# Gate phase reworked: row finishing and the sum of squares moved to GpSimd, with new instruction orders on all five engines

A Trainium2 kernel in raw Bass, reviewed for correctness before it was run.

## The reference

~~~python
import math
import jax, jax.numpy as jnp
from jax import lax
import numpy as np
D_MODEL = 2048
BATCH = 1
SEQ = 512
DEPTH = 1
S5_WIDTH = D_MODEL // 4
S5_GROUP = 16
S5_GROUPS = S5_WIDTH // S5_GROUP
S5_STATE = 64
S5_DT_MIN = 1e-3
S5_DT_MAX = 1e-1
POOL_WIDTH = D_MODEL // 4
POOL_WINDOWS = (2, 4, 8, 16)
POOL_NGROUPS = len(POOL_WINDOWS)
POOL_GROUP = POOL_WIDTH // POOL_NGROUPS
GLA_HEADS = 4
GLA_V_WIDTH = D_MODEL // 2
GLA_K_WIDTH = GLA_V_WIDTH // 2
GLA_DK = GLA_K_WIDTH // GLA_HEADS
GLA_DV = GLA_V_WIDTH // GLA_HEADS
GLA_GATE_RANK = 16
GLA_TAU = 16.0
GLA_CHUNK = 64
MIX_WIDTH = S5_WIDTH + POOL_WIDTH + GLA_V_WIDTH
IN_SPLITS = (S5_WIDTH, POOL_WIDTH, GLA_K_WIDTH, GLA_K_WIDTH, GLA_V_WIDTH, GLA_GATE_RANK, GLA_V_WIDTH)
IN_WIDTH = sum(IN_SPLITS)
D_FF = 5632
CONV_WIDTH = 3
PLE_DIM = 256
EPS = 1e-6
kernel_name = "hymba_s5_pool_gla_hybrid"
def rmsnorm(x, w):
    xf = x.astype(jnp.float32)
    y = xf * lax.rsqrt(jnp.mean(xf * xf, axis=-1, keepdims=True) + EPS) * w.astype(jnp.float32)
    return y.astype(x.dtype)
def _linear_recurrence_op(e1, e2):
    a1, b1 = e1
    a2, b2 = e2
    return a1 * a2, a2 * b1 + b2
def s5_mixer(u, a_re, a_im, log_dt, b_re, b_im, c_re, c_im, d_skip, w_glu, b_glu):
    bsz, L, _ = u.shape
    uf = u.astype(jnp.float32).reshape(bsz, L, S5_GROUPS, S5_GROUP)
    A = lax.complex(a_re.astype(jnp.float32), a_im.astype(jnp.float32))
    dt = jnp.exp(log_dt.astype(jnp.float32))[:, None]
    A_bar = jnp.exp(A * dt)
    Bm = lax.complex(b_re.astype(jnp.float32), b_im.astype(jnp.float32))
    B_bar = ((A_bar - 1.0) / A)[..., None] * Bm
    Bu = jnp.einsum('blgc,gnc->blgn', uf.astype(jnp.complex64), B_bar)
    a = jnp.broadcast_to(A_bar, Bu.shape)
    _, states = lax.associative_scan(_linear_recurrence_op, (a, Bu), axis=1)
    Cm = lax.complex(c_re.astype(jnp.float32), c_im.astype(jnp.float32))
    y = jnp.einsum('blgn,gcn->blgc', states, Cm).real
    y = y + d_skip.astype(jnp.float32).reshape(S5_GROUPS, S5_GROUP) * uf
    y = jax.nn.gelu(y.reshape(bsz, L, S5_WIDTH))
    glu = jax.nn.sigmoid(y @ w_glu.astype(jnp.float32) + b_glu.astype(jnp.float32))
    return (y * glu).astype(u.dtype)
def pool_mixer(z, w_pool, pool_scale):
    bsz, L, _ = z.shape
    zf = z.astype(jnp.float32).reshape(bsz, L, POOL_NGROUPS, POOL_GROUP)
    csum = lax.cumsum(zf, axis=1)
    cpad = jnp.pad(csum, ((0, 0), (1, 0), (0, 0), (0, 0)))
    pos = jnp.arange(1, L + 1, dtype=jnp.float32)[None, :, None]
    outs = []
    for gi, w in enumerate(POOL_WINDOWS):
        hi = cpad[:, 1:, gi]
        lo = jnp.pad(cpad[:, :L + 1 - w, gi], ((0, 0), (w - 1, 0), (0, 0)))
        count = jnp.minimum(pos, float(w))
        outs.append((hi - lo) / count)
    pooled = jnp.stack(outs, axis=2) - zf
    mixed = jnp.einsum('blgc,gcd->blgd', pooled, w_pool.astype(jnp.float32))
    mixed = mixed.reshape(bsz, L, POOL_WIDTH) * pool_scale.astype(jnp.float32)
    return mixed.astype(z.dtype)
def gla_chunked(q, k, v, g):
    bsz, L, H, dk = q.shape
    dv = v.shape[-1]
    n = L // GLA_CHUNK
    def to_chunks(t):
        return t.reshape(bsz, n, GLA_CHUNK, H, t.shape[-1]).transpose(0, 3, 1, 2, 4)
    q, k, v, g = to_chunks(q) * (dk ** -0.5), to_chunks(k), to_chunks(v), to_chunks(g)
    b = jnp.cumsum(g, axis=3)
    b_last = b[:, :, :, -1:, :]
    q_dec = q * jnp.exp(b)
    k_dec = k * jnp.exp(-b)
    scores = jnp.einsum('bhntd,bhnsd->bhnts', q_dec, k_dec)
    causal = jnp.tril(jnp.ones((GLA_CHUNK, GLA_CHUNK), dtype=bool))
    scores = jnp.where(causal, scores, 0.0)
    o_intra = jnp.einsum('bhnts,bhnsv->bhntv', scores, v)
    kv_chunk = jnp.einsum('bhnsd,bhnsv->bhndv', k * jnp.exp(b_last - b), v)
    chunk_decay = jnp.exp(b_last[:, :, :, 0, :])
    def step(S, inp):
        dec, kv_n = inp
        return dec[..., None] * S + kv_n, S
    S0 = jnp.zeros((bsz, H, dk, dv), dtype=jnp.float32)
    _, S_prev = lax.scan(step, S0, (chunk_decay.transpose(2, 0, 1, 3), kv_chunk.transpose(2, 0, 1, 3, 4)))
    S_prev = S_prev.transpose(1, 2, 0, 3, 4)
    o_inter = jnp.einsum('bhntd,bhndv->bhntv', q_dec, S_prev)
    o = o_intra + o_inter
    return o.transpose(0, 2, 3, 1, 4).reshape(bsz, L, H, dv)
def gla_mixer(q, k, v, g_lr, r, w_a2, b_a, norm_w):
    bsz, L, _ = q.shape
    f32 = jnp.float32
    qh = q.astype(f32).reshape(bsz, L, GLA_HEADS, GLA_DK)
    kh = k.astype(f32).reshape(bsz, L, GLA_HEADS, GLA_DK)
    vh = v.astype(f32).reshape(bsz, L, GLA_HEADS, GLA_DV)
    logit = g_lr.astype(f32) @ w_a2.astype(f32) + b_a.astype(f32)
    log_alpha = (jax.nn.log_sigmoid(logit) / GLA_TAU).reshape(bsz, L, GLA_HEADS, GLA_DK)
    o = gla_chunked(qh, kh, vh, log_alpha)
    o = rmsnorm(o, norm_w).reshape(bsz, L, GLA_V_WIDTH)
    return (o * jax.nn.silu(r.astype(f32))).astype(q.dtype)
def conv_glu_ffn(a, w_up, conv_w, conv_b, w_down):
    L = a.shape[1]
    up = a @ w_up
    gate, val = up[..., :D_FF], up[..., D_FF:]
    gp = jnp.pad(gate, ((0, 0), (CONV_WIDTH - 1, 0), (0, 0)))
    gc = conv_b
    for j in range(CONV_WIDTH):
        gc = gc + gp[:, j:j + L] * conv_w[j]
    return (jax.nn.silu(gc) * val) @ w_down
def setup_inputs(seed: int = 0) -> dict:
    key = jax.random.key(seed)
    ks = jax.random.split(key, 32)
    f32 = jnp.float32
    def nrm(k, shape, scale):
        return jax.random.normal(k, shape, f32) * scale
    def gain(k, shape):
        return 1.0 + 0.02 * jax.random.normal(k, shape, f32)
    n_idx = jnp.arange(S5_STATE, dtype=f32)
    a_re = -0.5 + 0.01 * jax.random.normal(ks[4], (DEPTH, S5_GROUPS, S5_STATE), f32)
    a_im = math.pi * n_idx + 0.01 * jax.random.normal(ks[5], (DEPTH, S5_GROUPS, S5_STATE), f32)
    log_dt = jax.random.uniform(ks[6], (DEPTH, S5_GROUPS), f32, math.log(S5_DT_MIN), math.log(S5_DT_MAX))
    return {
        "x": nrm(ks[0], (BATCH, SEQ, D_MODEL), 1.0),
        "p": nrm(ks[1], (DEPTH, BATCH, SEQ, PLE_DIM), 1.0),
        "norm_mix_w": gain(ks[2], (DEPTH, D_MODEL)),
        "w_in": nrm(ks[3], (DEPTH, D_MODEL, IN_WIDTH), D_MODEL ** -0.5),
        "s5_a_re": a_re,
        "s5_a_im": a_im,
        "s5_log_dt": log_dt,
        "s5_b_re": nrm(ks[7], (DEPTH, S5_GROUPS, S5_STATE, S5_GROUP), (2 * S5_GROUP) ** -0.5),
        "s5_b_im": nrm(ks[8], (DEPTH, S5_GROUPS, S5_STATE, S5_GROUP), (2 * S5_GROUP) ** -0.5),
        "s5_c_re": nrm(ks[9], (DEPTH, S5_GROUPS, S5_GROUP, S5_STATE), S5_STATE ** -0.5),
        "s5_c_im": nrm(ks[10], (DEPTH, S5_GROUPS, S5_GROUP, S5_STATE), S5_STATE ** -0.5),
        "s5_d": nrm(ks[11], (DEPTH, S5_WIDTH), 1.0),
        "s5_w_glu": nrm(ks[12], (DEPTH, S5_WIDTH, S5_WIDTH), S5_WIDTH ** -0.5),
        "s5_b_glu": nrm(ks[13], (DEPTH, S5_WIDTH), 0.02),
        "pool_w": nrm(ks[14], (DEPTH, POOL_NGROUPS, POOL_GROUP, POOL_GROUP), POOL_GROUP ** -0.5),
        "pool_scale": gain(ks[15], (DEPTH, POOL_WIDTH)),
        "gla_w_a2": nrm(ks[16], (DEPTH, GLA_GATE_RANK, GLA_K_WIDTH), GLA_GATE_RANK ** -0.5),
        "gla_b_a": nrm(ks[17], (DEPTH, GLA_K_WIDTH), 0.1),
        "gla_norm_w": gain(ks[18], (DEPTH, GLA_DV)),
        "w_out": nrm(ks[19], (DEPTH, MIX_WIDTH, D_MODEL), MIX_WIDTH ** -0.5),
        "norm_ffn_w": gain(ks[20], (DEPTH, D_MODEL)),
        "w_up": nrm(ks[21], (DEPTH, D_MODEL, 2 * D_FF), D_MODEL ** -0.5),
        "conv_w": nrm(ks[22], (DEPTH, CONV_WIDTH, D_FF), CONV_WIDTH ** -0.5),
        "conv_b": nrm(ks[23], (DEPTH, D_FF), 0.02),
        "w_down": nrm(ks[24], (DEPTH, D_FF, D_MODEL), D_FF ** -0.5),
        "norm_ple_w": gain(ks[25], (DEPTH, D_MODEL)),
        "w_ple": nrm(ks[26], (DEPTH, PLE_DIM, D_MODEL), PLE_DIM ** -0.5),
        "w_pg": nrm(ks[27], (DEPTH, D_MODEL, D_MODEL), D_MODEL ** -0.5),
        "final_norm_w": gain(ks[28], (D_MODEL,)),
    }
def reference(x, p, norm_mix_w, w_in, s5_a_re, s5_a_im, s5_log_dt, s5_b_re, s5_b_im, s5_c_re, s5_c_im,
              s5_d, s5_w_glu, s5_b_glu, pool_w, pool_scale, gla_w_a2, gla_b_a, gla_norm_w, w_out,
              norm_ffn_w, w_up, conv_w, conv_b, w_down, norm_ple_w, w_ple, w_pg, final_norm_w):
    h = x
    split_at = list(np.cumsum(IN_SPLITS)[:-1])
    for i in range(DEPTH):
        a = rmsnorm(h, norm_mix_w[i])
        z = a @ w_in[i]
        u_s5, z_pool, q, k, v, g_lr, r = jnp.split(z, split_at, axis=-1)
        y_s5 = s5_mixer(u_s5, s5_a_re[i], s5_a_im[i], s5_log_dt[i], s5_b_re[i], s5_b_im[i],
                        s5_c_re[i], s5_c_im[i], s5_d[i], s5_w_glu[i], s5_b_glu[i])
        y_pool = pool_mixer(z_pool, pool_w[i], pool_scale[i])
        y_gla = gla_mixer(q, k, v, g_lr, r, gla_w_a2[i], gla_b_a[i], gla_norm_w[i])
        mixed = jnp.concatenate([y_s5, y_pool, y_gla], axis=-1)
        h = h + (mixed @ w_out[i]).astype(h.dtype)
        f = conv_glu_ffn(rmsnorm(h, norm_ffn_w[i]), w_up[i], conv_w[i], conv_b[i], w_down[i])
        h = h + f.astype(h.dtype)
        gate = jax.nn.sigmoid(rmsnorm(h, norm_ple_w[i]) @ w_pg[i])
        h = h + ((p[i] @ w_ple[i]) * gate).astype(h.dtype)
    return rmsnorm(h, final_norm_w)
_drawn_inputs = setup_inputs
def setup_inputs(seed=0):
    import zlib
    import numpy as np
    out = dict(_drawn_inputs(seed))
    spreads = {}
    factors = {'norm_mix_w': 3.201,
     's5_a_re': 64.0,
     's5_a_im': 32.92,
     's5_log_dt': 33.576,
     's5_b_re': 46.44,
     's5_b_im': 45.712,
     's5_c_re': 46.304,
     's5_c_im': 46.232,
     's5_b_glu': 200.0,
     'pool_scale': 80.459,
     'gla_b_a': 3.683,
     'gla_norm_w': 72.27,
     'norm_ffn_w': 13.673,
     'conv_b': 19.309,
     'norm_ple_w': 200.0,
     'final_norm_w': 20.312,
     'w_pg': 22.2,
     'p': 8.0,
     's5_d': 3.597,
     's5_w_glu': 6.246,
     'w_ple': 8.0}
    for name, (base, spread) in spreads.items():
        noise = np.random.default_rng([zlib.crc32(name.encode()), seed]).standard_normal(out[name].shape)
        drawn = base * np.exp(spread * noise) if base else spread * noise
        out[name] = __import__('jax').numpy.asarray(drawn.astype(out[name].dtype))
    for name, factor in factors.items():
        out[name] = (out[name] * factor).astype(out[name].dtype)
    return out
~~~

## The kernel before

This version passed the check below.

Parts that the change does not touch are left out, as marked.

~~~python
from contextlib import ExitStack, contextmanager
import math
import concourse.bass as bass
from concourse import mybir
P = 128
SEQ = 512
D = 2048
KT = D // P
D_FF = 5632
FT = D_FF // P
QUARTERS = 4
QT = FT // QUARTERS
PLE_KT = 2
EPS = 1e-6
X_GROUPS = [0, 2, 4, 6, 8, 12, 16]
FIRST_CHUNKS = 4
CHUNK_OF = {0: 0, 1: 1, 3: 2, 4: 3}
WARM = 20
WARM_GATE = 10
WARM_ROOT = 9
POOL_OUT = 5
OUT_ORDER = [6, 7, 8, 0, 9, 10, 1, 11, 12, 2, 13, 15, 3, 14, 4]
PLE_SLOTS = 6
PLE_BANKS = [3, 4, 5, 6, 7, 0, 1] * 2 + [3, 0]
S5_TILES = 4
PAIRS = 16
STATES = 64
POOL_TILES = 4
HEADS = 4
CHUNK = 64
CHUNKS = SEQ // CHUNK
SPANS = SEQ // P
COPIES = 3
DV = 256
RANK = 16
N_U, N_Q, N_K, N_G, N_V, N_POOL, N_R = 0, 4, 8, 12, 13, 21, 25
IN_TILES = 33
V_SLOTS = 4
V_BANKS = [[4, 5, 1, 0], [2, 3, 6, 7]]
OUT0 = IN_TILES
STD0 = OUT0 + KT
STD_PAIRS = 4
DOWN0 = STD0 + 2 * STD_PAIRS
DOWN_END = DOWN0 + QUARTERS * KT
PLE0 = DOWN_END
PG0 = PLE0 + 2
PLE_PER = KT // 2
FAST = FT - STD_PAIRS
PRODUCTS = 7
FAST_UNROLL = 4
FAST_LOOPS = 9
HALF_T = SEQ // 2
HALF_K = KT // 2
RING = 4
BLOCK = HALF_K * P
A11, S3, S2, S1, A12, A22, S4 = range(PRODUCTS)
MADE_BEFORE = [2, 2, 3, 4, 6, 6, 7]
MID_SLOTS = 5
MID_CHUNKS = (QT + 1) // 2
GATES = KT // 2
EARLY = [A11, S1, S3, S2]
LATE = [A12, A22, S4]
# ... lines 63 to 65 left out
PER_BATCH = PAIRS // S5_BATCHES
STEPS = 4
BLOCKS = SEQ // STEPS
TURN_AT = [5, 7, 9, 11]
INTRA_AT = [6, 8, 11, 13]
DRIVE_AT = [6, 8, 10, 13]
READ_AT = [8, 10, 13, 15]
SKIP_AT = [10, 12, 15, 17]
SPLIT_SCAN_AT = 10
GELU_SLOT = 18
HEAD_SLOT = 22
PC = {}
# ... lines 78 to 83 left out
N_PARAMS = _at
TWO_PI = 2.0 * math.pi
# ... lines 86 to 89 left out
TO_INT = 1.5 * 2.0 ** 23
TO_2_16 = 1.5 * 2.0 ** 7
SIN_SCALE = 6.283185
# ... lines 93 to 95 left out
ALU = mybir.AluOpType
ACT = mybir.ActivationFunctionType
# ... lines 98 to 116 left out
def build(nc, A):
    with ExitStack() as ctx:
        def sb(name, shape, dt=F32, where=ctx):
            return where.enter_context(nc.sbuf_tensor(name, shape, dt))
        def sem(name):
            return ctx.enter_context(nc.semaphore(name))
# ... lines 123 to 148 left out
        Y = sb("Y", [P, KT, SEQ])
# ... lines 150 to 157 left out
        QKV = sb("QKV", [P, KT, SEQ], where=mix)
# ... lines 159 to 164 left out
        Q = [sb(f"Q{s}", [P, 2, PER_BATCH, STEPS + 1, 32], where=s5) for s in range(2)]
# ... lines 166 to 179 left out
        S = sb("S", [P, SPANS - 1, DV], where=gla)
# ... lines 181 to 248 left out
        CM = QKV[:, 14:16, :]
# ... lines 250 to 258 left out
        u_dram = nc.dram_tensor("u_blocks", [S5_BATCHES, PER_BATCH, STEPS, 32, BLOCKS], F32, kind="Internal").ap()
        h_dram = nc.dram_tensor("h_kept", [P, KT, SEQ], F32, kind="Internal").ap()
        mid_dram = nc.dram_tensor("mid_kept", [FT, P, SEQ], F32, kind="Internal").ap()
        ple_dram = nc.dram_tensor("ple_kept", [P, KT, SEQ], F32, kind="Internal").ap()
        y_dram = nc.dram_tensor("y_blocks_out", [S5_BATCHES, PER_BATCH, STEPS, 32, BLOCKS], F32, kind="Internal").ap()
        bank = [ctx.enter_context(nc.psum_tensor(f"bank{b}", [P, SEQ], F32)) for b in range(8)]
# ... lines 265 to 391 left out
        def ple_row_sent(eng, j):
            s, at = ple_sent[j % PLE_SLOTS]
            eng.wait_ge(s, at + 16 * (j // PLE_SLOTS + 1))
        def ple_all_sent(eng):
            for j in range(KT - PLE_SLOTS, KT):
# ... lines 397 to 401 left out
        gb_lo, GB_LO = xb_lo_made, PRODUCTS
        h_back, H_BACK = s5_in, 80
        raw_in, RAW_IN = {A11: x_in[0], S3: x_in[1], A12: x_in[2], A22: x_in[3]}, 16
        g_sums, G_SUMS = s_made, 2 * FAST + 1
        gate_ready, GATE_READY = o_var, HEADS
        value_ready, VALUE_READY = o_scale, HEADS
        ple_landed, PLE_LANDED = wpool_in, 16
        ple_used = sem("ple_used")
        last_ple, LAST_PLE = a2_in, 48
        ss_added, SS_ADDED = mid_out, 16 * FT
        value_sig, VALUE_SIG = o_root, HEADS
        value_h = sem("value_h")
        value_sq, VALUE_SQ = o_squared, HEADS
        gate_sq, GATE_SQ = kv_made, HEADS
        gate_made = sem("gate_made")
        h_made = sem("h_made")
        scaled = sem("scaled")
        out_made = sem("out_made")
        out_pool_made = sem("out_pool_made")
# ... lines 421 to 424 left out
        W_FULL, W_G, W_DOWN = D, KT * RANK, QT * P
        def num(i, each, at):
            return at if i is None else each * i + at
        def ring(tensors, c, b, rows=False):
# ... lines 429 to 435 left out
        def gate_raw(c, b):
            upper, lower = w_raw[0], w_raw[1]
            s4_place = Y[:, KT - 2:KT, :].rearrange("p k t -> p (k t)") if c < GATES - 1 else lower[:, 0:BLOCK]
            return {A11: upper[:, 0:BLOCK], S1: upper[:, 0:BLOCK], A12: upper[:, BLOCK:], S4: s4_place,
                    S3: lower[:, 0:BLOCK], S2: lower[:, 0:BLOCK], A22: lower[:, BLOCK:]}[b]
        def gate_index(c, b):
            return PRODUCTS * (FAST + c) + b
        def sums_made(c, b):
            return {S2: 2 * c + min(c, 1) + 1, S1: 2, S4: 2 * c + 3}[b]
        def place(c, b, part=0, width=1):
            at = {A11: 0, A12: 0, S2: 1, S1: 2, S4: 2, S3: 3, A22: 3}[b]
            return bank[(4, 0)[c % 2] + at][:, part * HALF_T:(part + width) * HALF_T]
# ... lines 448 to 471 left out
        def _(sp):
# ... lines 473 to 535 left out
            for s in range(2):
                weights(OUT0 + s, 0, A["w_out"][s], W_FULL)
            sp.wait_ge(y_gla_made, 2 * HEADS)
            sp.dma_start(x_res[:, 0:2, :], A["x"][:, 0:2, :]).then_inc(xres_in[0], 16)
            def keep_h(i):
# ... lines 541 to 574 left out
            sp.wait_ge(xb_lo_made, PRODUCTS)
            sp.wait_ge(mid_out, 16 * QT)
            sp.wait_ge(blk_lo, PRODUCTS * (FAST - 1))
            sp.dma_start(Y[:, 8:12, :], mid_dram[0:4].rearrange("t p n -> p t n")).then_inc(first_mid_in[0], 16)
# ... lines 579 to 589 left out
            def mid_in_raw(m):
                first, n, at = mid_chunk(m)
                if m < MID_SLOTS:
                    sp.wait_ge(product_done, PRODUCTS * FAST)
                else:
                    before, had, _ = mid_chunk(m - MID_SLOTS)
                    sp.wait_ge(mid_lo_made, before + had)
                sp.wait_ge(mid_out, 16 * (first + n))
                sp.dma_start(mid_raw[:, at:at + n, :],
                             mid_dram[first:first + n].rearrange("t p n -> p t n")).then_inc(mid_in[m % MID_SLOTS], 16)
# ... lines 600 to 605 left out
            for q in range(QUARTERS):
                for i in range(KT // 2):
# ... lines 608 to 615 left out
                    if q == QUARTERS - 1 and i == 0:
                        sp.wait_ge(mid_out, 16 * FT)
                        sp.wait_ge(mid_lo_made, FT)
                        sp.dma_start(p_raw[:], A["p"]).then_inc(p_landed, 16)
                    if q == QUARTERS - 1 and i >= 2:
# ... lines 621 to 624 left out
            park_h(KT // 2 - 1)
            def gate_raw_in(c, b):
                if c == 0:
                    sp.wait_ge(lo_made, PLE0 + (1 if b in (S3, A22) else 2))
                elif b == A11:
                    sp.wait_ge(blk_lo, gate_index(c - 1, S1) + 1)
                elif b == S3:
                    sp.wait_ge(g_sums, G_SUMS + 4 * c)
                else:
                    sp.wait_ge(blk_lo, gate_index(c - 1, b) + 1)
                part = slice(BLOCK, 2 * BLOCK) if b in (A12, A22) else slice(0, BLOCK)
                sp.dma_start(gate_raw(c, b), A["w_pg"][2 * c + (b in (S3, A22))][:, part]).then_inc(raw_in[b], 16)
            def ple_row_in(n):
                if n:
                    sp.wait_ge(ple_used, n)
                c = n // 2
                sp.dma_start(ple_in_use[:], ple_dram[:, 2 * c + 1 - n % 2, :]).then_inc(ple_landed, 16)
            for b in (S3, A22, A11, A12):
                gate_raw_in(0, b)
            for j in range(KT):
                sp.wait_ge(ple_out, j + 1)
                sp.dma_start(ple_dram[:, j, :], ple_stage[:, j % PLE_SLOTS, :]).then_inc(ple_sent[j % PLE_SLOTS][0], 16)
            ple_all_sent(sp)
            sp.wait_ge(sq_used, 3 * KT)
            ple_row_in(0)
            sp.wait_ge(gb_lo, GB_LO + PRODUCTS * HALF_K - 3 * (HALF_K - 1))
            def h_rows_in(c):
                two = slice(2 * c, 2 * c + 2)
                if c == GATES - 1:
                    sp.wait_ge(blk_lo, gate_index(c - 1, S4) + 1)
                sp.dma_start(Y[:, two, :], h_dram[:, two, :]).then_inc(h_back, 16)
            h_rows_in(0)
            for c in range(GATES):
                if c:
                    ple_row_in(2 * c - 1)
                if c < GATES - 1:
                    gate_raw_in(c + 1, S3)
                    gate_raw_in(c + 1, A11)
                    gate_raw_in(c + 1, A12)
                if c:
                    ple_row_in(2 * c)
                    h_rows_in(c)
                if c < GATES - 1:
                    gate_raw_in(c + 1, A22)
            sp.wait_ge(blk_lo, gate_index(GATES - 1, S1) + 1)
            sp.dma_start(w_raw[0][:, 0:SEQ], ple_dram[:, KT - 2, :]).then_inc(last_ple, 16)
            for e in range(2):
                sp.wait_ge(out_made, e + 1)
                sp.dma_start(A["out"][:, POOL_OUT, in_half(e)], Y[:, POOL_OUT, in_half(e)]).then_inc(written, 16)
            for j in OUT_ORDER:
                sp.wait_ge(*((out_pool_made, j + 1) if j < POOL_OUT else (out_made, (j + 2 if j < KT - 2 else 2 * KT - 1 - j) - POOL_OUT)))
                sp.dma_start(A["out"][:, j, :], Y[:, j, :]).then_inc(written, 16)
            sp.wait_ge(written, 16 * (KT + 1))
        @block.tensor
        def _(pe):
# ... lines 680 to 709 left out
            def spread_sum(n_squares, src, out):
                pe.wait_ge(sq_used, n_squares)
                nc.tensor.matmul(out[:], ones[:], src, start=True, stop=True).then_inc(sum_spread, 1)
            def sum_tokens(n_squares, parts, out, done):
                if n_squares:
                    pe.wait_ge(sq_used, n_squares)
                for j in range(4):
                    for e, src in enumerate(parts):
                        m = nc.tensor.matmul(out[:, j:j + 1], src[:, j * P:(j + 1) * P], ones[:, 0:1],
                                             start=e == 0, stop=e == len(parts) - 1)
                m.then_inc(done, 1)
            def spread(made, n, src, out, done):
                pe.wait_ge(made, n)
                nc.tensor.matmul(out[:], ones[:], src, start=True, stop=True).then_inc(done, 1)
            def turn_push(c):
                pe.wait_ge(push_made, c + 1)
# ... lines 726 to 789 left out
            def head_logits(h):
# ... lines 791 to 796 left out
                if h >= 2:
                    pe.wait_ge(o_norm, h - 1)
                nc.tensor.matmul(bank[7][:], w_a2_parts[:, h * P:(h + 1) * P], g_parts[:], start=True,
                                 stop=True).then_inc(logits_made, 1)
# ... lines 801 to 829 left out
            def head_o(h):
                pe.wait_ge(sc_masked, h + 1)
                pe.wait_ge(S_made, h + 1)
                pe.wait_ge(span_made, 2 * h + 2)
                pe.wait_ge(logits_out, min(h + 2, HEADS))
                if h:
                    pe.wait_ge(o_norm, h)
                for j in range(SPANS):
                    ts = slice(j * P, (j + 1) * P)
# ... lines 839 to 946 left out
            def fast_pair(i, c, first=False):
                for b in range(PRODUCTS):
# ... lines 949 to 964 left out
                    for k in range(HALF_K):
# ... lines 966 to 968 left out
                        last = nc.tensor.matmul(place(c, b), w_l[:, ks], xb[b][:, k, 0, :], start=False,
                                                stop=k == HALF_K - 1, skip_group_check=True)
                    last.then_inc(product_done, 1)
            fast_pair(None, 0, True)
            with pe.Fori(0, FAST_LOOPS) as i:
# ... lines 974 to 1007 left out
            def gate_pair(c):
                for b in range(PRODUCTS):
                    pe.wait_ge(blk_lo, gate_index(c, b) + 1)
                    if c == 0:
                        pe.wait_ge(gb_lo, GB_LO + 4 * HALF_K + (LATE.index(b) + 1 if b in LATE else 0))
                        if b == 0:
                            pe.wait_ge(ple_out, KT - 2)
                    if c == 1 and b == 0:
                        pe.wait_ge(evacuated, DOWN_END)
                        pe.wait_ge(ple_out, KT)
                        pe.wait_ge(rstd_made, 3)
                    if c >= 2 and b == 0:
                        pe.wait_ge(c12_made, FAST + c - 1)
# ... lines 1021 to 1024 left out
                    if b == S4:
                        pe.wait_ge(c22_made, FAST + c + 1)
                    fresh = b in (S3, S2, A11, S1)
                    w_h, w_l = ring(w_hi, FAST + c, b), ring(w_lo, FAST + c, b)
                    for k in range(HALF_K):
                        ks = slice(k * P, (k + 1) * P)
                        last = product(place(FAST + c, b), w_h[:, ks], w_l[:, ks], gb[b][:, k, 0, :], gb[b][:, k, 1, :],
                                       fresh and k == 0, k == HALF_K - 1, onto=True)
                    last.then_inc(product_done, 1)
                    if c == 0 and b == S3:
                        spread(diag_made, 3, c_value, bank[2], rstd_spread)
            for c in range(GATES):
                gate_pair(c)
            sums = bank[5][:, 0:4]
            pe.wait_ge(ss_added, SS_ADDED + 16 * (KT - 2))
            pe.wait_ge(value_sq, VALUE_SQ + GATES)
            for e, src in enumerate((h_ss[:], c_value)):
                for j in range(4):
                    nc.tensor.matmul(sums[:, j:j + 1], src[:, j * P:(j + 1) * P], ones[:, 0:1],
                                     start=e == 0 and j == 0, stop=False, skip_group_check=True)
            for _ in range(WARM_GATE):
                nc.tensor.matmul(bank[4][:, 0:P], ones[:], ident[:], start=True, stop=True)
            for j in range(4):
                if j % 2 == 0:
                    pe.wait_ge(gate_sq, GATE_SQ + GATES + j // 2)
                m = nc.tensor.matmul(sums[:, j:j + 1], c_gate[:, j * P:(j + 1) * P], ones[:, 0:1], start=False, stop=j == 3,
                                     skip_group_check=True)
# ... lines 1052 to 1058 left out
            m.then_inc(rstd_spread, 1)
            nc.tensor.matmul(bank[7][:], ones[:], c_value, start=True, stop=True).then_inc(rstd_spread, 1)
        @block.scalar
        def _(act):
# ... lines 1063 to 1165 left out
            def head_scale_out(h):
# ... lines 1167 to 1169 left out
                for j in range(SPANS):
                    m = nc.scalar.activation(v_heads[:, h, j, :], o_place(j), ACT.Copy, scale=norm4[:, 1, j:j + 1])
                m.then_inc(o_norm, 1)
            def gate_glu(j):
                act.wait_ge(glu_done, j + 1)
# ... lines 1175 to 1329 left out
            def keep_m1(i, c):
                act.wait_ge(product_done, num(i, FAST_UNROLL * PRODUCTS, PRODUCTS * c + A11 + 1))
                if i is not None or c:
                    act.wait_ge(u2_made, num(i, FAST_UNROLL, c))
                nc.scalar.activation(m_one, place(c, A11, 0, 2), ACT.Copy).then_inc(m1_kept, 1)
            def take_c11(i, c):
                act.wait_ge(product_done, num(i, FAST_UNROLL * PRODUCTS, PRODUCTS * c + A12 + 1))
                act.wait_ge(conv_made, num(i, FAST_UNROLL, c + STD_PAIRS))
                nc.scalar.activation(c11, place(c, A12), ACT.Copy).then_inc(m1_kept, 1)
            def fast_pair(i, c, first=False, last=False):
                block_half(i, c, S1)
# ... lines 1341 to 1385 left out
            for c in range(1 + FAST_LOOPS * FAST_UNROLL, FAST):
                fast_pair(None, c, last=c == FAST - 1)
            act.wait_ge(product_done, PRODUCTS * FAST - 2)
            w_half(DOWN0, width=W_DOWN)
            for t in range(4, 8):
                mid_half(0, t)
            act.wait_ge(product_done, PRODUCTS * FAST)
            w_half(DOWN0 + 1, width=W_DOWN, used=1)
            for t in range(8, QT):
# ... lines 1395 to 1415 left out
            def late_half(b, src):
# ... lines 1417 to 1421 left out
                nc.scalar.activation(gb[b][:, :, 0, :], src, ACT.Copy).then_inc(gb_hi, 1)
            def gate_half(c, b):
                if b in (A11, A12, A22):
                    act.wait_ge(raw_in[b], RAW_IN + 16 * (c + 1))
# ... lines 1426 to 1429 left out
                else:
                    act.wait_ge(product_done, gate_index(c, b) - (RING - 1))
                nc.scalar.activation(ring(w_hi, FAST + c, b), gate_raw(c, b), ACT.Copy).then_inc(blk_hi, 1)
            for q in range(QUARTERS):
                for j in range(KT):
                    last_q = q == QUARTERS - 1
                    if last_q and j == 2:
                        act.wait_ge(p_landed, P_LANDED + 16)
                        act.wait_ge(mid_lo_made, FT)
                        for k in range(PLE_KT):
                            nc.scalar.activation(p_hi[:, k, :], p_raw[:, k, :], ACT.Copy).then_inc(p_hi_made, 1)
# ... lines 1441 to 1479 left out
            late_half(S4, B22)
            def gate_sigmoid(n, c_tile, ready, made, e=slice(0, SEQ)):
                act.wait_ge(ready, HEADS + n)
                nc.scalar.activation(c_tile[:, e], c_tile[:, e], ACT.Sigmoid).then_inc(made, 1)
            def gate_square(n, c_tile, j, made, done, e=slice(0, SEQ)):
                act.wait_ge(made, n)
                nc.scalar.activation(c_tile[:, e], Y[:, j, e], ACT.Square).then_inc(done, 1)
            def scale_out(j):
                nc.scalar.activation(Y[:, j, :], Y[:, j, :], ACT.Identity, scale=par("final", j)).then_inc(scaled, 1)
            def scale_pair(c):
                act.wait_ge(value_sq, VALUE_SQ + c + 1)
                act.wait_ge(gate_sq, GATE_SQ + c + 1)
                scale_out(2 * c)
                scale_out(2 * c + 1)
            for c in range(GATES):
                if c:
                    gate_half(c, S1)
                gate_half(c, A12)
                if c:
                    gate_square(c, c_value, 2 * c - 1, value_h, value_sq)
                    gate_sigmoid(c, c_gate, gate_ready, gate_made)
                gate_half(c, A22)
                if c:
                    gate_square(c, c_gate, 2 * c - 2, h_made, gate_sq)
                if c == 0:
                    act.wait_ge(rstd_spread, 3)
                    nc.scalar.activation(rstd[:], bank[2][:], ACT.Copy).then_inc(rstd_made, 1)
                gate_half(c, S4)
                if c >= 2:
                    scale_pair(c - 2)
                if c < GATES - 1:
                    gate_half(c + 1, A11)
                    gate_half(c + 1, S3)
                    gate_half(c + 1, S2)
                else:
                    scale_pair(c - 1)
                    gate_sigmoid(GATES, c_gate, gate_ready, gate_made, in_half(0))
                gate_sigmoid(c + 1, c_value, value_ready, value_sig)
            gate_square(GATES, c_gate, KT - 2, h_made, gate_sq, in_half(0))
            gate_square(GATES, c_value, KT - 1, value_h, value_sq)
            gate_sigmoid(GATES + 1, c_gate, gate_ready, gate_made, in_half(1))
            act.wait_ge(value_sq, VALUE_SQ + GATES)
            scale_out(KT - 1)
            gate_square(GATES + 1, c_gate, KT - 2, h_made, gate_sq, in_half(1))
            root(3, norm4[:, 1, :], norm4[:, 0, :])
            act.wait_ge(gate_sq, GATE_SQ + GATES + 1)
            scale_out(KT - 2)
            act.wait_ge(rstd_spread, 5)
            nc.scalar.activation(rstd[:], bank[7][:], ACT.Copy).then_inc(rstd_made, 1)
        @block.vector
        def _(dve):
# ... lines 1531 to 1568 left out
            def rms(n, spread, v):
                dve.wait_ge(sum_spread, n + 1)
                ts(v, spread[:], 1.0 / D, EPS, ALU.mult, ALU.add).then_inc(var_made, 1)
                dve.wait_ge(root_made, n + 1)
                newton(rstd[:], v, spread[:]).then_inc(rstd_made, 1)
                dve.wait_ge(rstd_made, n + 1)
            def rms_small(src, scale, made, root, diag, n, dst, between=None):
                v, y, t = norm4[:, 0, :], norm4[:, 1, :], norm4[:, 2, :]
# ... lines 1577 to 1655 left out
            def head_gate(h):
# ... lines 1657 to 1670 left out
                if h:
                    dve.wait_ge(scores_made, h)
                nc.vector.tensor_copy(k_cross[:], halves(k_tail, 0)).then_inc(tail_made, 1)
                dve.wait_ge(tail_made, 2 * h + 2)
                tt(halves(k_tail, 0), halves(k_tail, 0), second_last, ALU.add).then_inc(diff_made, 1)
# ... lines 1676 to 1924 left out
            def take_c11(i, c):
                dve.wait_ge(m1_kept, num(i, 2 * FAST_UNROLL, 2 * c + 2))
                tt(c11, c11, place(c, A12, 1), ALU.add).then_inc(c11_made, 1)
            def take_c12(i, c):
                dve.wait_ge(product_done, num(i, FAST_UNROLL * PRODUCTS, PRODUCTS * c + S4 + 1))
                link(tt(c12, place(c, S4), u2, ALU.subtract))
                tt(c12, c12, place(c, S4, 1), ALU.add).then_inc(c12_made, 1)
            def convolve(i, c):
                dve.wait_ge(silu_made, num(i, 2 * FAST_UNROLL, 2 * c + STD_PAIRS + 1))
# ... lines 1934 to 2018 left out
            gate_value(None, FAST - 1)
            dve.wait_ge(mid_made, FT)
            link(nc.vector.memset(h_ss[:], 0.0))
            def add_down(q, j):
# ... lines 2023 to 2030 left out
                row = last_row(j) if q == QUARTERS - 1 else j
                tt(Y[:, row, :], Y[:, row, :], bank[n % 2][:], ALU.add).then_inc(evacuated, 1)
                if n + 2 <= PLE0:
                    w_rest(n + 2, width=W_DOWN if n + 2 < DOWN_END else W_FULL)
                if q == QUARTERS - 1:
                    dve.wait_ge(squared, 2 * KT + j + 1)
                    tt(h_ss[:], h_ss[:], h_sq[:], ALU.add).then_inc(sq_used, 1)
                    dve.wait_ge(sq_used, 2 * KT + j + 1)
            def t_sum(dst, a, b, op=ALU.subtract):
# ... lines 2040 to 2085 left out
                dve.wait_ge(gb_hi, GB_HI + n)
                tt(gb[b][:, :, 1, :], src, gb[b][:, :, 0, :].bitcast(F32), ALU.subtract).then_inc(gb_lo, 1)
            def gate_rest(c, b):
                dve.wait_ge(blk_hi, gate_index(c, b) + 1)
                tt(ring(w_lo, FAST + c, b), gate_raw(c, b), ring(w_hi, FAST + c, b).bitcast(F32), ALU.subtract).then_inc(blk_lo, 1)
            def gate_s3(c):
                dve.wait_ge(raw_in[A11], RAW_IN + 16 * (c + 1))
                dve.wait_ge(raw_in[S3], RAW_IN + 16 * (c + 1))
                tt(gate_raw(c, S3), gate_raw(c, A11), gate_raw(c, S3), ALU.add).then_inc(g_sums, 1)
            def gate_sums(c):
                dve.wait_ge(raw_in[A22], RAW_IN + 16 * (c + 1))
                dve.wait_ge(blk_lo, gate_index(c, S3) + 1)
                tt(gate_raw(c, S2), gate_raw(c, A22), gate_raw(c, S2), ALU.add).then_inc(g_sums, 1)
                dve.wait_ge(g_sums, G_SUMS + 4 * c + 2)
                dve.wait_ge(blk_lo, gate_index(c, A11) + 1)
                tt(gate_raw(c, S1), gate_raw(c, S2), gate_raw(c, S1), ALU.subtract).then_inc(g_sums, 1)
            def gate_s4(c):
                dve.wait_ge(raw_in[A12], RAW_IN + 16 * (c + 1))
                dve.wait_ge(g_sums, G_SUMS + 4 * c + 3)
                dve.wait_ge(blk_lo, gate_index(c, S2) + 1)
                tt(gate_raw(c, S4), gate_raw(c, A12), gate_raw(c, S2), ALU.add).then_inc(g_sums, 1)
            def gate_c12(c):
                dve.wait_ge(product_done, gate_index(c, S4) + 1)
                c12 = c_gate[:, in_half(1)]
                tt(c12, place(FAST + c, S4), gu2, ALU.subtract).then_inc(c12_made, 1)
                dve.wait_ge(c12_made, FAST + c + 1)
                tt(c12, c12, rstd[:, in_half(1)], ALU.mult).then_inc(gate_ready, 1)
            def gate_u(c):
                dve.wait_ge(product_done, gate_index(c, S2) + 1)
                sp2 = place(FAST + c, S2)
                link(nc.vector.tensor_copy(gu2, place(FAST + c, A11)))
                tt(gu2, sp2, gu2, ALU.subtract).then_inc(u2_made, 1)
                dve.wait_ge(u2_made, FAST + c + 1)
                tt(gu3, gu2, place(FAST + c, S3), ALU.subtract).then_inc(u3_made, 1)
                dve.wait_ge(u3_made, FAST + c + 1)
            def gate_c22(c):
                dve.wait_ge(product_done, gate_index(c, S1) + 1)
                if c:
                    dve.wait_ge(ss_added, SS_ADDED + 16 * (2 * c - 1))
                tt(c_value[:, in_half(1)], gu3, place(FAST + c, S1), ALU.subtract).then_inc(c22_made, 1)
            def gate_c11(c):
                dve.wait_ge(product_done, gate_index(c, A12) + 1)
                if c:
                    dve.wait_ge(ss_added, SS_ADDED + 32 * c)
                ins = tt(c_gate[:, in_half(0)], place(FAST + c, A12), rstd[:, in_half(0)], ALU.mult)
                if c == GATES - 1:
                    ins.then_inc(gate_ready, 1)
            def gate_c21(c):
                dve.wait_ge(product_done, gate_index(c, A22) + 1)
                tt(c_value[:, in_half(0)], gu2, place(FAST + c, A22), ALU.subtract).then_inc(c21_made, 1)
                dve.wait_ge(c22_made, FAST + c + 1)
                dve.wait_ge(c21_made, FAST + c + 1)
                tt(c_value, c_value, rstd[:], ALU.mult).then_inc(value_ready, 1)
            def finish_value(c):
                dve.wait_ge(value_sig, VALUE_SIG + c + 1)
                dve.wait_ge(ple_landed, PLE_LANDED + 16 * (2 * c + 1))
                tt(c_value, c_value, ple_in_use[:], ALU.mult).then_inc(ple_used, 1)
                dve.wait_ge(ple_used, 2 * c + 1)
                dve.wait_ge(h_back, H_BACK + 16 * (c + 1))
                tt(Y[:, 2 * c + 1, :], Y[:, 2 * c + 1, :], c_value, ALU.add).then_inc(value_h, 1)
            def finish_gate(c):
                dve.wait_ge(gate_made, c + 1)
                dve.wait_ge(ple_landed, PLE_LANDED + 16 * (2 * c + 2))
                tt(c_gate, c_gate, ple_in_use[:], ALU.mult).then_inc(ple_used, 1)
                dve.wait_ge(ple_used, 2 * c + 2)
                tt(Y[:, 2 * c, :], Y[:, 2 * c, :], c_gate, ALU.add).then_inc(h_made, 1)
            def finish_last(e):
                part, y = c_gate[:, in_half(e)], Y[:, KT - 2, in_half(e)]
                dve.wait_ge(gate_made, GATES + e)
                dve.wait_ge(last_ple, LAST_PLE + 16)
                link(tt(part, part, w_raw[0][:, in_half(e)], ALU.mult))
                dve.wait_ge(h_back, H_BACK + 16 * GATES)
                tt(y, y, part, ALU.add).then_inc(h_made, 1)
            late_rest(A12, B21)
            gate_s3(0)
            gate_rest(0, A11)
            gate_rest(0, S3)
            gate_sums(0)
            gate_rest(0, S2)
            gate_rest(0, S1)
            late_rest(A22, T4)
            dve.wait_ge(ple_done, KT)
            dve.wait_ge(sum_spread, 3)
            rms_small(bank[2], 1.0 / D, var_made, root_made, diag_made, 3, c_value)
            gate_rest(0, A12)
            late_rest(S4, B22)
            dve.wait_ge(gb_lo, GB_LO + PRODUCTS * HALF_K - 3 * (HALF_K - 1))
            gate_s4(0)
            for c in range(GATES):
                if c:
                    gate_c12(c - 1)
                    gate_rest(c, S1)
                if c:
                    gate_rest(c, A12)
                    finish_gate(c - 1)
                gate_rest(c, A22)
                gate_u(c)
                if c == 0:
                    dve.wait_ge(rstd_made, 3)
                gate_rest(c, S4)
                gate_c22(c)
                if c < GATES - 1:
                    gate_rest(c + 1, A11)
                    gate_s3(c + 1)
                    gate_rest(c + 1, S3)
                    gate_sums(c + 1)
                gate_c11(c)
                gate_c21(c)
                if c < GATES - 1:
                    gate_rest(c + 1, S2)
                    gate_s4(c + 1)
                else:
                    finish_last(0)
                finish_value(c)
            gate_c12(GATES - 1)
            finish_last(1)
            dve.wait_ge(sum_spread, 4)
            v, y, t = norm4[:, 0, :], norm4[:, 1, :], norm4[:, 2, :]
            ts(v, bank[5][:, 0:4], 1.0 / D, EPS, ALU.mult, ALU.add).then_inc(var_made, 1)
            dve.wait_ge(root_made, 4)
            link(newton(y, v, t))
            for j in range(4):
                ts(c_value[:, j * P:(j + 1) * P], ident[:], y[:, j:j + 1], None, ALU.mult).then_inc(diag_made, 1)
            dve.wait_ge(rstd_spread, 4)
            dve.wait_ge(scaled, POOL_OUT + 1)
# ... lines 2211 to 2217 left out
        def _(pool):
# ... lines 2219 to 2222 left out
            def s5_constants():
# ... lines 2224 to 2246 left out
                link(tt(c[8], c[18], c[7], ALU.subtract))
                nc.gpsimd.memset(intra[:], 0.0).then_inc(intra_zeroed, 1)
                pool.wait_ge(step_trig, 1)
                pool.wait_ge(size_made, 1)
# ... lines 2251 to 2372 left out
            def keep_mid(i, f):
                kept = mid_dram[num(i, FAST_UNROLL, f)]
                pool.wait_ge(mid_made, num(i, FAST_UNROLL, f + 1))
                pool.dma_start(kept, val[:]).then_inc(mid_out, 16)
            def add_in(i, c):
                gate, value = [A["w_up"][num(i, 2 * FAST_UNROLL, 2 * (c + STD_PAIRS) + z)] for z in range(2)]
                pool.wait_ge(up_in[c % 2], num(i, 32 * (FAST_UNROLL // 2), 32 * (c // 2 + 1)))
                if c > 1:
                    pool.wait_ge(s3_made, num(i, 16 * FAST_UNROLL, 16 * (c - 1)))
                pool.dma_start(raw_block(c, S3), gate[:, 0:BLOCK], accum_op=ALU.add).then_inc(s3_made, 16)
                if c:
                    pool.wait_ge(s1_in[c % 2], num(i, 16 * (FAST_UNROLL // 2), S1_FROM + 16 * ((c + 1) // 2)))
                    if c > 1:
                        pool.wait_ge(s1_made, num(i, 16 * FAST_UNROLL, 16 * (c - 1)))
                    pool.dma_start(raw_block(c, S1), value[:, BLOCK:].rearrange("p (k t) -> p k t", t=HALF_T), accum_op=ALU.add).then_inc(s1_made, 16)
            for f in range(STD_PAIRS):
                keep_mid(None, f)
            add_in(None, 1)
            with pool.Fori(0, FAST_LOOPS) as i:
                for c in range(1, 1 + FAST_UNROLL):
                    add_in(i, c + 1)
                    keep_mid(i, c + STD_PAIRS - 1)
            for c in range(1 + FAST_LOOPS * FAST_UNROLL, FAST):
                if c < FAST - 1:
                    add_in(None, c + 1)
                keep_mid(None, c + STD_PAIRS - 1)
            keep_mid(None, FT - 1)
            def add_squares(n, done, c_tile):
                pool.wait_ge(done, HEADS + n // 2 + 1)
                if n:
                    pool.wait_ge(ss_added, SS_ADDED + 16 * n)
                if n == 0:
                    pool.dma_start(h_ss[:], c_tile).then_inc(ss_added, 16)
                else:
                    pool.dma_start(h_ss[:], c_tile, accum_op=ALU.add).then_inc(ss_added, 16)
            for c in range(GATES - 1):
                add_squares(2 * c, value_sq, c_value)
                add_squares(2 * c + 1, gate_sq, c_gate)
            pool.wait_ge(scaled, POOL_OUT)
            pool.wait_ge(rstd_made, 4)
            for j in range(POOL_OUT):
                tt(Y[:, j, :], Y[:, j, :], rstd[:], ALU.mult).then_inc(out_pool_made, 1)
INPUTS = ["x", "p", "params", "ident", "corr", "iota", "causal", "s5_b", "s5_c", "w_in", "w_in_g", "w_a2", "w_glu",
          "w_pool", "w_out", "w_up", "w_down", "w_ple", "w_pg"]
def lay_out(x, p, norm_mix_w, w_in, s5_a_re, s5_a_im, s5_log_dt, s5_b_re, s5_b_im, s5_c_re, s5_c_im, s5_d,
            s5_w_glu, s5_b_glu, pool_w, pool_scale, gla_w_a2, gla_b_a, gla_norm_w, w_out, norm_ffn_w, w_up,
# ... lines 2419 to 2468 left out
def kernel(**inputs):
# ... lines 2470 to 2474 left out
    A = {n: nc.dram_tensor(f"in_{n}", arrays[n].shape, mybir.dt.from_np(arrays[n].dtype), kind="ExternalInput").ap()
         for n in INPUTS}
    A["out"] = nc.dram_tensor("out_h", (P, KT, SEQ), F32, kind="ExternalOutput").ap()
# ... lines 2478 to 2482 left out
~~~

## The change

The change takes load off VectorE in the eight gate pairs. The multiply by the PLE row and the residual add move to GpSimd as `finish_row`, and the running sum of squares becomes GpSimd arithmetic instead of accumulating DMAs, counted on `o_norm`. The orders on SP, PE, ACT and DVE are rearranged so that weight halves, PSUM reads and sigmoids start as early as their inputs allow. The broadcast of the third norm's rstd moves later in pair 0, and VectorE waits for it only where rstd is first multiplied in.

~~~diff
--- before.py
+++ after.py
@@ -407,9 +407,9 @@
         value_ready, VALUE_READY = o_scale, HEADS
         ple_landed, PLE_LANDED = wpool_in, 16
         ple_used = sem("ple_used")
         last_ple, LAST_PLE = a2_in, 48
-        ss_added, SS_ADDED = mid_out, 16 * FT
+        ss_added, SS_ADDED = o_norm, HEADS
         value_sig, VALUE_SIG = o_root, HEADS
         value_h = sem("value_h")
         value_sq, VALUE_SQ = o_squared, HEADS
         gate_sq, GATE_SQ = kv_made, HEADS
@@ -638,11 +638,14 @@
                 if n:
                     sp.wait_ge(ple_used, n)
                 c = n // 2
                 sp.dma_start(ple_in_use[:], ple_dram[:, 2 * c + 1 - n % 2, :]).then_inc(ple_landed, 16)
-            for b in (S3, A22, A11, A12):
+            for b in (S3, A22):
                 gate_raw_in(0, b)
             for j in range(KT):
+                if j == 3:
+                    for b in (A11, A12):
+                        gate_raw_in(0, b)
                 sp.wait_ge(ple_out, j + 1)
                 sp.dma_start(ple_dram[:, j, :], ple_stage[:, j % PLE_SLOTS, :]).then_inc(ple_sent[j % PLE_SLOTS][0], 16)
             ple_all_sent(sp)
             sp.wait_ge(sq_used, 3 * KT)
@@ -660,13 +663,12 @@
                 if c < GATES - 1:
                     gate_raw_in(c + 1, S3)
                     gate_raw_in(c + 1, A11)
                     gate_raw_in(c + 1, A12)
+                    gate_raw_in(c + 1, A22)
                 if c:
                     ple_row_in(2 * c)
                     h_rows_in(c)
-                if c < GATES - 1:
-                    gate_raw_in(c + 1, A22)
             sp.wait_ge(blk_lo, gate_index(GATES - 1, S1) + 1)
             sp.dma_start(w_raw[0][:, 0:SEQ], ple_dram[:, KT - 2, :]).then_inc(last_ple, 16)
             for e in range(2):
                 sp.wait_ge(out_made, e + 1)
@@ -1030,14 +1032,14 @@
                         ks = slice(k * P, (k + 1) * P)
                         last = product(place(FAST + c, b), w_h[:, ks], w_l[:, ks], gb[b][:, k, 0, :], gb[b][:, k, 1, :],
                                        fresh and k == 0, k == HALF_K - 1, onto=True)
                     last.then_inc(product_done, 1)
-                    if c == 0 and b == S3:
+                    if c == 0 and b == S1:
                         spread(diag_made, 3, c_value, bank[2], rstd_spread)
             for c in range(GATES):
                 gate_pair(c)
             sums = bank[5][:, 0:4]
-            pe.wait_ge(ss_added, SS_ADDED + 16 * (KT - 2))
+            pe.wait_ge(ss_added, SS_ADDED + KT - 2)
             pe.wait_ge(value_sq, VALUE_SQ + GATES)
             for e, src in enumerate((h_ss[:], c_value)):
                 for j in range(4):
                     nc.tensor.matmul(sums[:, j:j + 1], src[:, j * P:(j + 1) * P], ones[:, 0:1],
@@ -1493,29 +1495,30 @@
                 scale_out(2 * c + 1)
             for c in range(GATES):
                 if c:
                     gate_half(c, S1)
+                    gate_sigmoid(c, c_gate, gate_ready, gate_made)
                 gate_half(c, A12)
                 if c:
                     gate_square(c, c_value, 2 * c - 1, value_h, value_sq)
-                    gate_sigmoid(c, c_gate, gate_ready, gate_made)
                 gate_half(c, A22)
+                gate_half(c, S4)
                 if c:
                     gate_square(c, c_gate, 2 * c - 2, h_made, gate_sq)
                 if c == 0:
                     act.wait_ge(rstd_spread, 3)
                     nc.scalar.activation(rstd[:], bank[2][:], ACT.Copy).then_inc(rstd_made, 1)
-                gate_half(c, S4)
-                if c >= 2:
-                    scale_pair(c - 2)
                 if c < GATES - 1:
                     gate_half(c + 1, A11)
                     gate_half(c + 1, S3)
+                    gate_sigmoid(c + 1, c_value, value_ready, value_sig)
                     gate_half(c + 1, S2)
+                    if c >= 1:
+                        scale_pair(c - 1)
                 else:
                     scale_pair(c - 1)
                     gate_sigmoid(GATES, c_gate, gate_ready, gate_made, in_half(0))
-                gate_sigmoid(c + 1, c_value, value_ready, value_sig)
+                    gate_sigmoid(c + 1, c_value, value_ready, value_sig)
             gate_square(GATES, c_gate, KT - 2, h_made, gate_sq, in_half(0))
             gate_square(GATES, c_value, KT - 1, value_h, value_sq)
             gate_sigmoid(GATES + 1, c_gate, gate_ready, gate_made, in_half(1))
             act.wait_ge(value_sq, VALUE_SQ + GATES)
@@ -2091,12 +2094,13 @@
             def gate_s3(c):
                 dve.wait_ge(raw_in[A11], RAW_IN + 16 * (c + 1))
                 dve.wait_ge(raw_in[S3], RAW_IN + 16 * (c + 1))
                 tt(gate_raw(c, S3), gate_raw(c, A11), gate_raw(c, S3), ALU.add).then_inc(g_sums, 1)
-            def gate_sums(c):
+            def gate_s2(c):
                 dve.wait_ge(raw_in[A22], RAW_IN + 16 * (c + 1))
                 dve.wait_ge(blk_lo, gate_index(c, S3) + 1)
                 tt(gate_raw(c, S2), gate_raw(c, A22), gate_raw(c, S2), ALU.add).then_inc(g_sums, 1)
+            def gate_s1(c):
                 dve.wait_ge(g_sums, G_SUMS + 4 * c + 2)
                 dve.wait_ge(blk_lo, gate_index(c, A11) + 1)
                 tt(gate_raw(c, S1), gate_raw(c, S2), gate_raw(c, S1), ALU.subtract).then_inc(g_sums, 1)
             def gate_s4(c):
@@ -2109,25 +2113,27 @@
                 c12 = c_gate[:, in_half(1)]
                 tt(c12, place(FAST + c, S4), gu2, ALU.subtract).then_inc(c12_made, 1)
                 dve.wait_ge(c12_made, FAST + c + 1)
                 tt(c12, c12, rstd[:, in_half(1)], ALU.mult).then_inc(gate_ready, 1)
+            def gate_m1(c):
+                dve.wait_ge(product_done, gate_index(c, A11) + 1)
+                link(nc.vector.tensor_copy(gu2, place(FAST + c, A11)))
             def gate_u(c):
                 dve.wait_ge(product_done, gate_index(c, S2) + 1)
                 sp2 = place(FAST + c, S2)
-                link(nc.vector.tensor_copy(gu2, place(FAST + c, A11)))
                 tt(gu2, sp2, gu2, ALU.subtract).then_inc(u2_made, 1)
                 dve.wait_ge(u2_made, FAST + c + 1)
                 tt(gu3, gu2, place(FAST + c, S3), ALU.subtract).then_inc(u3_made, 1)
                 dve.wait_ge(u3_made, FAST + c + 1)
             def gate_c22(c):
                 dve.wait_ge(product_done, gate_index(c, S1) + 1)
                 if c:
-                    dve.wait_ge(ss_added, SS_ADDED + 16 * (2 * c - 1))
+                    dve.wait_ge(ss_added, SS_ADDED + 2 * c - 1)
                 tt(c_value[:, in_half(1)], gu3, place(FAST + c, S1), ALU.subtract).then_inc(c22_made, 1)
             def gate_c11(c):
                 dve.wait_ge(product_done, gate_index(c, A12) + 1)
                 if c:
-                    dve.wait_ge(ss_added, SS_ADDED + 32 * c)
+                    dve.wait_ge(ss_added, SS_ADDED + 2 * c)
                 ins = tt(c_gate[:, in_half(0)], place(FAST + c, A12), rstd[:, in_half(0)], ALU.mult)
                 if c == GATES - 1:
                     ins.then_inc(gate_ready, 1)
             def gate_c21(c):
@@ -2142,14 +2148,8 @@
                 tt(c_value, c_value, ple_in_use[:], ALU.mult).then_inc(ple_used, 1)
                 dve.wait_ge(ple_used, 2 * c + 1)
                 dve.wait_ge(h_back, H_BACK + 16 * (c + 1))
                 tt(Y[:, 2 * c + 1, :], Y[:, 2 * c + 1, :], c_value, ALU.add).then_inc(value_h, 1)
-            def finish_gate(c):
-                dve.wait_ge(gate_made, c + 1)
-                dve.wait_ge(ple_landed, PLE_LANDED + 16 * (2 * c + 2))
-                tt(c_gate, c_gate, ple_in_use[:], ALU.mult).then_inc(ple_used, 1)
-                dve.wait_ge(ple_used, 2 * c + 2)
-                tt(Y[:, 2 * c, :], Y[:, 2 * c, :], c_gate, ALU.add).then_inc(h_made, 1)
             def finish_last(e):
                 part, y = c_gate[:, in_half(e)], Y[:, KT - 2, in_half(e)]
                 dve.wait_ge(gate_made, GATES + e)
                 dve.wait_ge(last_ple, LAST_PLE + 16)
@@ -2159,9 +2159,10 @@
             late_rest(A12, B21)
             gate_s3(0)
             gate_rest(0, A11)
             gate_rest(0, S3)
-            gate_sums(0)
+            gate_s2(0)
+            gate_s1(0)
             gate_rest(0, S2)
             gate_rest(0, S1)
             late_rest(A22, T4)
             dve.wait_ge(ple_done, KT)
@@ -2174,30 +2175,33 @@
             for c in range(GATES):
                 if c:
                     gate_c12(c - 1)
                     gate_rest(c, S1)
-                if c:
+                    gate_m1(c)
                     gate_rest(c, A12)
-                    finish_gate(c - 1)
+                else:
+                    gate_m1(c)
                 gate_rest(c, A22)
                 gate_u(c)
-                if c == 0:
-                    dve.wait_ge(rstd_made, 3)
                 gate_rest(c, S4)
                 gate_c22(c)
                 if c < GATES - 1:
+                    gate_s3(c + 1)
                     gate_rest(c + 1, A11)
-                    gate_s3(c + 1)
+                if c == 0:
+                    dve.wait_ge(rstd_made, 3)
+                gate_c11(c)
+                if c < GATES - 1:
                     gate_rest(c + 1, S3)
-                    gate_sums(c + 1)
-                gate_c11(c)
-                gate_c21(c)
-                if c < GATES - 1:
+                    gate_s2(c + 1)
+                    gate_c21(c)
+                    gate_s1(c + 1)
                     gate_rest(c + 1, S2)
                     gate_s4(c + 1)
                 else:
+                    gate_c21(c)
                     finish_last(0)
-                finish_value(c)
+                    finish_value(c)
             gate_c12(GATES - 1)
             finish_last(1)
             dve.wait_ge(sum_spread, 4)
             v, y, t = norm4[:, 0, :], norm4[:, 1, :], norm4[:, 2, :]
@@ -2396,17 +2400,26 @@
                 if c < FAST - 1:
                     add_in(None, c + 1)
                 keep_mid(None, c + STD_PAIRS - 1)
             keep_mid(None, FT - 1)
+            def finish_row(n, ready, at, c_tile, done):
+                row = 2 * (n // 2) + 1 - n % 2
+                pool.wait_ge(ready, at)
+                pool.wait_ge(ple_landed, PLE_LANDED + 16 * (n + 1))
+                tt(c_tile, c_tile, ple_in_use[:], ALU.mult).then_inc(ple_used, 1)
+                pool.wait_ge(ple_used, n + 1)
+                pool.wait_ge(h_back, H_BACK + 16 * (n // 2 + 1))
+                tt(Y[:, row, :], Y[:, row, :], c_tile, ALU.add).then_inc(done, 1)
             def add_squares(n, done, c_tile):
                 pool.wait_ge(done, HEADS + n // 2 + 1)
-                if n:
-                    pool.wait_ge(ss_added, SS_ADDED + 16 * n)
                 if n == 0:
-                    pool.dma_start(h_ss[:], c_tile).then_inc(ss_added, 16)
+                    nc.gpsimd.tensor_copy(h_ss[:], c_tile).then_inc(ss_added, 1)
                 else:
-                    pool.dma_start(h_ss[:], c_tile, accum_op=ALU.add).then_inc(ss_added, 16)
+                    pool.wait_ge(ss_added, SS_ADDED + n)
+                    tt(h_ss[:], h_ss[:], c_tile, ALU.add).then_inc(ss_added, 1)
             for c in range(GATES - 1):
+                finish_row(2 * c, value_sig, VALUE_SIG + c + 1, c_value, value_h)
+                finish_row(2 * c + 1, gate_made, c + 1, c_gate, h_made)
                 add_squares(2 * c, value_sq, c_value)
                 add_squares(2 * c + 1, gate_sq, c_gate)
             pool.wait_ge(scaled, POOL_OUT)
             pool.wait_ge(rstd_made, 4)
~~~

## The check

The check is the build for the chip, then a run in the instruction-level simulator with its race detector on. The run must end, and the outputs must be finite and agree with the reference within bounds. The ways it can end:

A. it passes
B. a data race: two accesses to the same memory (SBUF, PSUM or DRAM) that nothing orders, a PSUM bank conflict among them
C. a semaphore race: a wait that different increments can meet, or an increment or clear that is not ordered with a wait and can change what the wait sees
D. deadlock or hang: instructions wait on each other for ever, whether the build finds the cycle, the simulator stops, or the run times out
E. NaN or inf turns up in an output or on the way
F. wrong values: finite, but they differ from the reference by more than the check allows
G. a read of memory that was never written or still holds another tile's data, or an access out of bounds
H. the build refuses the kernel: no space, an operand or instruction that the hardware rules do not allow, or a check of the builder such as low-precision accumulation
I. the chip stops the program with an error

## The review, before the run

**Counts on reused semaphores.** `ss_added` starts at `o_norm` = 4, one increment per head. Pool adds 14 (c = 0..6, two each). PE waits for 4 + 14, `gate_c22(c)` for 4 + 2c − 1, `gate_c11(c)` for 4 + 2c. All match.

`value_h` gets 7 from Pool and 1 from DVE. `h_made` gets 7 and 2. `ple_used` gets 14 and 1. DVE's late increments follow Pool's because `gate_c22(7)` and `gate_c11(7)` wait for `ss_added` at 17 and 18, and `ple_landed` at 15 rows needs `ple_used` at 14.

**Order counters.** `blk_hi` and `blk_lo` still advance A11, S3, S2, S1, A12, A22, S4. `g_sums` still advances s3, s2, s1, s4. Swapping `gate_s3(c+1)` with `gate_rest(c+1, A11)` only reorders two readers of A11.

**Raw weights.** A22 of pair c+1 loads after `blk_lo` of A22(c), and S3's earlier wait on `g_sums` covers the other readers. Holding A11 and A12 of pair 0 until j == 3 relaxes the old order for the first three row stores and puts the two loads behind `ple_out` at 3, which does not need them.

**Deadlock.** SP in trip c needs `ple_used` 2c − 1, which needs `value_sig` c from ACT trip c − 1. `gate_c22(c)` needs `add_squares(2c-2)`, behind `finish_row(2c-1)`, which needs `gate_c12(c-1)` at the head of the same DVE trip. ACT's sigmoid and square precede everything that waits on them. No cycle found.

**Pool.** Each dependent pair has a semaphore wait (`ple_used`, `ss_added`), which the Trainium skill's GPSIMD page requires between Pool instructions when other cores' partitions are read. All operands are in SBUF. The row index `2 * (n // 2) + 1 - n % 2` matches the load order.

**`gate_m1`.** It reads the A11 bank after A11 finishes, while PE writes other banks. The visible order still puts the copy before `u2_made`. The PE waits before A12 and A22 are not shown but are not part of the change. `gu2`'s last reader, `gate_c12(c-1)`, has been waited for.

**`c_value` in pair 0: least trusted.** `rms_small(..., 3, c_value)` fills all 512 columns of `c_value` with the diagonal blocks. PE reads them in `spread(diag_made, 3, c_value, bank[2], rstd_spread)`. DVE next overwrites columns 256..511 in `gate_c22(0)`: `tt(c_value[:, in_half(1)], gu3, ...)`.

Formerly the spread followed S3, and `dve.wait_ge(rstd_made, 3)` stood before `gate_c22(0)`. That wait ran through ACT's copy of `bank[2]`, so the read was finished.

Now the spread is issued under `if c == 0 and b == S1`, after the S1 matmul that raises `product_done`. The wait on `rstd_made` sits after `gate_c22(0)`, just before `gate_c11`.

The waits left ahead of the write are:
- `product_done >= gate_index(0, S1) + 1`, raised by the instruction before the spread.
- `blk_hi` for S4. ACT now runs `gate_half(0, S4)` before `act.wait_ge(rstd_spread, 3)`, and its own product wait is `gate_index(0, S4) - 3`, which means only through S2.
- The `if c:` wait on `ss_added`, which is skipped for c = 0.

None of these follows the spread. As soon as S1 finishes, PE reads `c_value` for 512 columns while DVE may write half of it. Had the spread stayed after S3, PE order plus `product_done` for S1 would have covered the write. Moving both the spread and the wait leaves a write-after-read with no edge. If the write wins, rstd for tokens 256..511 is also wrong.

From pair 1 on, `c_value` is guarded by `ss_added`. `bank[2]` is safe, since PE waits `rstd_made` 3 before pair 1 uses it.

**Numerics.** The same fp32 operations run on another engine. No uninitialised read: `h_ss` is copied at n = 0 before any add.

Chances: A 8%, B 84%, C 2%, D 2%, E 0.5%, F 2%, G 0.5%, H 0.5%, I 0.5%.

Forecast: B.

## The result

The version failed with a data race.

~~~text
RaceCondition: Single-core race (core 0)
WRITE(u_two) without proper synchronization with prior op READ(u_two) which is PE instruction #9827, but this WRITE is only synchronized with PE instructions through #9826.
Prior Instruction I-5199 :  PE Matmult wait:S[diag_made]>=3 out=[dt.float32@bank2_set:[[512, 128], [1, 512]]] in=[dt.float32@u_two_set:[[512, 128], [1, 512]], dt.float32@ones_set:[[128, 128], [1, 128]]] start_tensor_calc=True stop_tensor_calc=True tile_size=(128, 128) tile_position=(0, 0)  update:S[rstd_spread]++1
Current Instruction I-10592 : DVE TensorTensor wait:S[product_done]>=284 out=[dt.float32@u_two_set+256:[[512, 128], [1, 256]]] in=[dt.float32@conv_in_set+256:[[514, 128], [1, 256]], dt.float32@bank6_set:[[512, 128], [1, 256]]] op=AluOpType.subtract  update:S[c22_made]++1
~~~

## The repair

A later version passed the same check. Against the failing version:

~~~diff
--- before.py
+++ after.py
@@ -2122,18 +2122,20 @@
                 sp2 = place(FAST + c, S2)
                 tt(gu2, sp2, gu2, ALU.subtract).then_inc(u2_made, 1)
                 dve.wait_ge(u2_made, FAST + c + 1)
                 tt(gu3, gu2, place(FAST + c, S3), ALU.subtract).then_inc(u3_made, 1)
                 dve.wait_ge(u3_made, FAST + c + 1)
             def gate_c22(c):
                 dve.wait_ge(product_done, gate_index(c, S1) + 1)
                 if c:
                     dve.wait_ge(ss_added, SS_ADDED + 2 * c - 1)
+                else:
+                    dve.wait_ge(rstd_spread, 3)
                 tt(c_value[:, in_half(1)], gu3, place(FAST + c, S1), ALU.subtract).then_inc(c22_made, 1)
             def gate_c11(c):
                 dve.wait_ge(product_done, gate_index(c, A12) + 1)
                 if c:
                     dve.wait_ge(ss_added, SS_ADDED + 2 * c)
                 ins = tt(c_gate[:, in_half(0)], place(FAST + c, A12), rstd[:, in_half(0)], ALU.mult)
                 if c == GATES - 1:
                     ins.then_inc(gate_ready, 1)
             def gate_c21(c):
~~~

## Why

**The fault.** In pair 0, `c_value` has two uses. `rms_small(bank[2], 1.0 / D, var_made, root_made, diag_made, 3, c_value)` puts the diagonal blocks there, and PE reads all 512 columns in `spread(diag_made, 3, c_value, bank[2], rstd_spread)`. VectorE then reuses columns 256 to 511 in `gate_c22(0)`: `tt(c_value[:, in_half(1)], gu3, place(FAST + c, S1), ALU.subtract)`.

That reuse may start only after the spread has read its operand. The change removed every edge that said so:

- The spread moved from `if c == 0 and b == S3:` to `if c == 0 and b == S1:`. After S3 it preceded the S2 and S1 products, so the wait for S1 covered it. Now it comes directly after the S1 matmul that raises `product_done`.
- The VectorE wait `dve.wait_ge(rstd_made, 3)` moved from before `gate_rest(c, S4)` to after `gate_c22(c)`. ACT raises that count only after its own wait on the spread.
- On ACT, `gate_half(c, S4)` moved ahead of `act.wait_ge(rstd_spread, 3)`. In the old order, `blk_hi` for S4, which `gate_rest(0, S4)` waits for, also followed the spread.

**The message.** FAST = 44 − 4 = 40, so `gate_index(0, S1) + 1` = 7 × 40 + 3 + 1 = 284. This is the `wait:S[product_done]>=284` on the DVE instruction. The bank of S1 in pair 0 is 4 + 2 = 6, matching `bank6_set`, and the output is `u_two_set+256`, the upper half of `c_value`. The earlier operation is the matmul into `bank2_set` that waits for `S[diag_made]>=3` and updates `S[rstd_spread]`: the spread.

Its PE number is 9827, and the write is ordered only through 9826. That fits a spread standing one instruction behind the S1 matmul that the wait names. The `if c:` wait on `ss_added` does not apply at c = 0.

**The repair.** It adds two lines to `gate_c22`: `else:` and `dve.wait_ge(rstd_spread, 3)`. The increment sits on the spread matmul itself, so VectorE writes only once that read is complete. This cures the race; it does not merely silence the check.

It adds no cycle. The spread needs `diag_made` at 3, which VectorE raises in `rms_small` before the loop, and the S1 product, which does not depend on `gate_c22(0)`.

The lower half of `c_value` needed nothing. `gate_c21(0)` writes it after the `rstd_made` wait that remains before `gate_c11`.

The spread's new place, the ACT and VectorE orders, `finish_row` on GpSimd and the new `ss_added` counting all stay as they were. Since the repaired version passed, none of them fails this check once that wait is in place. Moving the spread back after S3 would also restore an edge; not run.

**Not settled.** The run does not show whether the write overtakes the read in time, nor what values would follow.

## On a chip

It could do harm: the Trainium skill's architecture overview calls unsynchronised concurrent access to the same memory a real hazard, and by the code a write that overtook the read would corrupt the sums in `bank[2]`, and so rstd, for those of tokens 256 to 511 whose columns it reached first. Whether VectorE arrives early enough depends on timing, which nothing shown measures.

## The review in hindsight

The review was right in both letter and place. The deciding step was to list the waits left in front of `gate_c22(0)` and see that the strongest is "raised by the instruction before the spread". The tool says the same with 9826 against 9827. It also checked that the ACT path through `blk_hi` no longer follows the spread, and that the `ss_added` wait is skipped at c = 0.

One point was left half said. It names the move of the spread and the move of the VectorE wait as together removing the order. Restoring ACT's old order would also have supplied an edge, because `gate_rest(0, S4)` waits for `blk_hi`. The review mentions the new ACT order but does not count it as a third removed edge.

## What to carry to other kernels

When a read is moved later in one engine's stream, check every reuse of its operand whose wait names an earlier instruction of that engine: such a wait covers nothing issued after the instruction that raises it. When a wait is moved later, list all the reads and writes it used to precede, not only the use of the value it is named for. Look separately at the first trip, where guards under `if c:` are absent and a scratch buffer may still hold something from before the loop.
